# A change to a kernel

A Trainium2 kernel in Tile for eight cores. Each change is traced through the code before it is run; then its result is given, and at the end why.

## The inputs

From the reference program:

~~~python
D_MODEL = 1024
BATCH = 1
SEQ = 512
DEPTH = 2
N_META = 16
C_CONV = D_MODEL
CONV_K = 31
HEAD_DIM = 64
N_HEADS = D_MODEL // (2 * HEAD_DIM)
V_DIM = 2 * HEAD_DIM
Q_W = N_HEADS * 2 * HEAD_DIM
K_W = N_HEADS * 2 * HEAD_DIM
V_W = N_HEADS * V_DIM
GATE_W = 2 * D_MODEL
N_IN = 2 * C_CONV + Q_W + K_W + V_W + GATE_W
SPLITS = (2 * C_CONV, 2 * C_CONV + Q_W, 2 * C_CONV + Q_W + K_W, 2 * C_CONV + Q_W + K_W + V_W)
D_FF = 4 * D_MODEL
ROPE_THETA = 10000.0
BLOCK_Q = 128
NORM_EPS = 1e-6
SUBLN_EPS = 1e-5
kernel_name = 'hybrid_conformer_conv_diff_attn_gated'
_drawn_inputs = setup_float32
def setup_float32(seed: int = 0) -> dict:
    key = jax.random.key(0)
    ks = jax.random.split(key, 20)
    f32 = jnp.float32
    nrm = lambda k, shape, s: jax.random.normal(k, shape, f32) * s
    return {
        'x': nrm(ks[0], (BATCH, SEQ, D_MODEL), 1.0),
        'meta_tokens': nrm(ks[1], (N_META, D_MODEL), 1.0),
        'norm_mix': 1.0 + nrm(ks[2], (DEPTH, D_MODEL), 0.02),
        'w_in': nrm(ks[3], (DEPTH, D_MODEL, N_IN), D_MODEL ** -0.5),
        'b_glu': nrm(ks[4], (DEPTH, 2 * C_CONV), 0.02),
        'conv_w': nrm(ks[5], (DEPTH, CONV_K, C_CONV), CONV_K ** -0.5),
        'conv_b': nrm(ks[6], (DEPTH, C_CONV), 0.02),
        'conv_ln_g': 1.0 + nrm(ks[7], (DEPTH, C_CONV), 0.02),
        'conv_ln_b': nrm(ks[8], (DEPTH, C_CONV), 0.02),
        'w_pw': nrm(ks[9], (DEPTH, C_CONV, D_MODEL), C_CONV ** -0.5),
        'b_pw': nrm(ks[10], (DEPTH, D_MODEL), 0.02),
        'q_norm': 1.0 + nrm(ks[11], (DEPTH, HEAD_DIM), 0.02),
        'k_norm': 1.0 + nrm(ks[12], (DEPTH, HEAD_DIM), 0.02),
        'lambdas': nrm(ks[13], (DEPTH, 4, HEAD_DIM), 0.1),
        'subln': 1.0 + nrm(ks[14], (DEPTH, V_DIM), 0.02),
        'w_o': nrm(ks[15], (DEPTH, D_MODEL, D_MODEL), D_MODEL ** -0.5),
        'norm_mlp': 1.0 + nrm(ks[16], (DEPTH, D_MODEL), 0.02),
        'w_up': nrm(ks[17], (DEPTH, D_MODEL, D_FF), D_MODEL ** -0.5),
        'w_down': nrm(ks[18], (DEPTH, D_FF, D_MODEL), 0.5 * D_FF ** -0.5),
    }
def setup_float32(seed=0):
    import zlib
    import numpy as np
    out = dict(_drawn_inputs(seed))
    spreads = {}
    factors = {'norm_mix': 2.897,
     'b_glu': 5.955,
     'conv_b': 3.32,
     'conv_ln_g': 5.775,
     'conv_ln_b': 6.531,
     'b_pw': 3.861,
     'q_norm': 5.998,
     'k_norm': 7.381,
     'subln': 5.524,
     'norm_mlp': 3.897}
    for name, (base, spread) in spreads.items():
        noise = np.random.default_rng([zlib.crc32(name.encode()), seed]).standard_normal(out[name].shape)
        drawn = base * np.exp(spread * noise) if base else spread * noise
        out[name] = __import__('jax').numpy.asarray(drawn.astype(out[name].dtype))
    for name, factor in factors.items():
        out[name] = (out[name] * factor).astype(out[name].dtype)
    return out
def setup_inputs():
    return {k: jnp.asarray(v).astype(jnp.bfloat16) for k, v in setup_float32(0).items()}
~~~

## The kernel

This version passes the check below. Parts that the changes do not touch are left out, as marked.

~~~python
import math
import ml_dtypes
import numpy as np
import concourse.bass as bass
from concourse import mybir
BF = mybir.dt.bfloat16
F32 = mybir.dt.float32
AF = mybir.ActivationFunctionType
OP = mybir.AluOpType
AX = mybir.AxisListType
ALL = ("core_a", "core_b", "hbm")
GROUPS = [list(range(8))]
DEPTH = 2
D = 1024
TOK = 528
META = 16
NCH = 2
NT = TOK // NCH
BLK = 88
NB = TOK // BLK
BPC = NB // NCH
# ... lines 22 to 26 left out
def input_shard_spec():
    return {
        "x": (None, None, ALL),
        "meta_tokens": (None, ALL),
        "norm_mix": (None, ALL),
        "norm_mlp": (None, ALL),
        "conv_w": (None, None, ALL),
        "conv_b": (None, ALL),
        "conv_ln_g": (None, ALL),
        "conv_ln_b": (None, ALL),
        "w_pw": (None, None, ALL),
        "b_pw": (None, ALL),
        "w_o": (None, None, ALL),
        "w_up": (None, None, ALL),
        "w_down": (None, ALL, None),
    }
def _bf(a):
    return np.asarray(a, dtype=np.float32).astype(ml_dtypes.bfloat16)
def _constants():
    p = np.arange(128)
    inv = 1.0 / (10000.0 ** (np.arange(0, 64, 2, dtype=np.float32) / 64.0))
    ang = np.arange(TOK, dtype=np.float32)[None, :] * inv.astype(np.float32)[p % 32][:, None]
    sign = np.where((p % 64) < 32, -1.0, 1.0)[:, None]
    cs = np.stack([np.cos(ang), np.sin(ang) * sign], axis=1).astype(np.float32)
    partner = (p // 64) * 64 + (p % 64 + 32) % 64
    rot = np.zeros((128, 128), np.float32)
    rot[partner, p] = 1.0
    blk = ((p[:, None] // 64) == (p[None, :] // 64)).astype(np.float32) / 64.0
    mask = np.zeros((128, 128), np.float32)
    q = np.arange(BLK)
    mask[:BLK, :BLK] = np.where(q[None, :] > q[:, None], NEG, 0.0)
    pk = np.concatenate(
        [
            np.eye(128, dtype=np.float32),
            blk,
# ... lines 62 to 89 stand in the diff
        tc.sbuf_pool(name="wts", bufs=1) as wp,
        tc.sbuf_pool(name="xch", bufs=1) as xp,
        tc.sbuf_pool(name="st", bufs=1) as sp,
        tc.sbuf_pool(name="wk", bufs=2) as wk,
        tc.psum_pool(name="acc", bufs=3) as pacc,
        tc.psum_pool(name="pair", bufs=2) as ppair,
        tc.psum_pool(name="tp", bufs=1) as ptp,
    ):
        def acc():
            return pacc.tile([128, 512], F32, name="acc")
        def pair():
            return ppair.tile([128, 2, 512], F32, name="pair")
# ... lines 102 to 181 stand in the diff
        nc.vector.memset(epsc[:, 2:3], SUB_EPS)
        ones8 = cp.tile([8, 2, 128], F32, name="ones8")
        nc.vector.memset(ones8[:, 0, :], 1.0)
        nc.vector.memset(ones8[:, 1, :], EPS / D)
        sel2 = cp.tile([128, 2, 2], BF, name="sel2")
        nc.vector.memset(sel2[:], 0.0)
        nc.vector.memset(sel2[:, 0, 0:1], 1.0)
# ... lines 189 to 221 stand in the diff
            nc.vector.tensor_tensor(
                out=lt[:],
                in0=cwt[:, l, :].rearrange("p (j c) -> p j c", j=4).unsqueeze(2).to_broadcast([32, 4, 4, 32]),
                in1=taps[:, 0:4].unsqueeze(1).unsqueeze(3).to_broadcast([32, 4, 4, 32]),
                op=OP.mult,
            )
            ps = acc()
            for j in range(4):
                nc.tensor.matmul(
                    ps[:, 8 * j : 8 * j + 8],
                    lt[:, j].rearrange("p t c -> p (t c)"),
                    taps[:, 4:12],
                    start=True,
                    stop=True,
                )
            w = cp.tile([128, 4, 8, 32], BF, name=f"wcv{l}")
            nc.vector.tensor_tensor(
                out=w[:],
                in0=ps[:, 0:32].rearrange("p (j m) -> p j m", j=4).unsqueeze(3).to_broadcast([128, 4, 8, 32]),
                in1=eye32.unsqueeze(1).unsqueeze(1).to_broadcast([128, 4, 8, 32]),
                op=OP.mult,
            )
            wcv.append(w)
        def xb(n, shape, dt=BF):
            return xp.tile(shape, dt, name=n)
        C = range(NCH)
        def per_chunk(n, shape, dt=BF):
            bufs = [xb(f"{n}{c}", shape, dt) for c in C]
            shared_bufs.extend(bufs)
            return {(l, c): bufs[c] for l in range(DEPTH) for c in C}
        shared_bufs = []
        e_u = per_chunk("eu", [128, 8, NT])
        aem = [xb(f"aem{c}", [128, 2, 8, NT]) for c in C]
        e_a = {(l, c): aem[c][:, 0] for l in range(DEPTH) for c in C}
        e_m = {(l, c): aem[c][:, 1] for l in range(DEPTH) for c in C}
        shared_bufs.extend(aem)
        e_v = per_chunk("ev", [128, 8, NT])
        e_d = per_chunk("ed", [128, 8, NT])
        s_u = per_chunk("su", [8, NT], F32)
        s_v = per_chunk("sv", [8, NT], F32)
        s_c = per_chunk("sc", [16, NT], F32)
        e_o = {
            c: aem[c][0:BLK].rearrange("p a r f -> p (a r f)")[:, 0 : BPC * D].rearrange(
                "p (b r f) -> p b r f", b=BPC, r=8
            )
            for c in C
        }
        shared = [t[:] for t in shared_bufs]
        n_sends = NCH * (8 * DEPTH + 2)
        with tc.collective(replica_groups=GROUPS, shared_outs=shared, sems=n_sends) as cc:
            free_sems = list(cc.sems)
            def send(dst, src, **pat):
                sem = free_sems.pop(0)
                inc = cc.remote_dma_broadcast_einops(dst, src, remote_sem=sem, **pat)
                cc.wait_inc(sem, inc, acquire=[dst])
            h = sp.tile([128, TOK], F32, name="h")
            padw = 31 + TOK
            abuf = [sp.tile([128, padw + 1], BF, name="abuf")] * DEPTH
            rep = [sp.tile([128, 4, 28 + TOK], BF, name="rep")] * DEPTH
            qkf = [sp.tile([128, 2, TOK], F32, name="qkf")] * DEPTH
            vtok = [sp.tile([BLK, NB, 128], BF, name="vtok")] * DEPTH
            nc.gpsimd.memset(abuf[0][:, 0:31], 0.0)
            def sl(c):
                return slice(c * NT, (c + 1) * NT)
# ... lines 286 to 299 stand in the diff
                nc.tensor.matmul(ps[0:1, 0:NT], onec[:], sq[:], start=True, stop=True)
# ... lines 301 to 306 stand in the diff
                ln = wk.tile([128, NT], F32, name="rln", tag="f1", bufs=6)
                nc.scalar.activation(out=ln[:], in_=ps[:, 0:NT], func=AF.Ln, scale=1.0 / D, bias=epsc[:, 0:1])
                r = wk.tile([128, NT], F32, name="rbc")
                nc.scalar.activation(out=r[:], in_=ln[:], func=AF.Exp, scale=scale_exp)
                return r
            def sigmoid_inplace(z, shape, tag, dt=BF):
                etag, ebufs = ("f1", 6) if len(shape) == 2 else ("f2", 4)
                e = wk.tile(shape, F32, name=f"sge{tag}", tag=etag, bufs=ebufs)
                nc.scalar.activation(out=e[:], in_=z, func=AF.Exp, scale=-1.0)
                nc.scalar.activation(out=e[:], in_=e[:], func=AF.Ln, bias=1.0)
                s = wk.tile(shape, dt, name=f"sgs{tag}")
                nc.scalar.activation(out=s[:], in_=e[:], func=AF.Exp, scale=-1.0)
                return s
            state = {}
            def proj(l, c, s, ps_ap, lo=False):
                srcs = [e_u[l, c]] + ([e_v[l, c]] if lo else [])
                for i, e in enumerate(srcs):
                    for k in range(8):
                        nc.tensor.matmul(
                            ps_ap,
                            win[l][:, s, k, :],
# ... lines 328 to 331 left out
            def stage_glu(l, c):
                r = rstd_bc(s_u[l, c], -0.5)
                state["r", l, c] = r
                pg = acc()
                proj(l, c, 1, pg[:, 0:NT])
                gz = wk.tile([128, NT], BF, name="gz", tag="b1", bufs=8)
                nc.vector.tensor_tensor(out=gz[:], in0=pg[:, 0:NT], in1=r[:], op=OP.mult)
                nc.vector.tensor_scalar(
                    out=gz[:], in0=gz[:], scalar1=col("b_glu", l, 1), scalar2=CLAMP, op0=OP.add, op1=OP.max
                )
                sg = sigmoid_inplace(gz[:], [128, NT], "g")
                pa = acc()
# ... lines 344 to 350 stand in the diff
                    in1=sg[:],
                    op0=OP.add,
                    op1=OP.mult,
                )
                x0, x1 = (0, 28 + NT) if c == 0 else (28 + NT, 28 + TOK)
                w = x1 - x0
                for jj in range(2):
                    pr = pair()
                    for u in range(2):
                        j = 2 * jj + u
                        for t in range(4):
                            nc.tensor.matmul(
                                pr[32 * t : 32 * t + 32, u, 0:w],
                                ident[:, 32 * j : 32 * j + 32],
                                abuf[l][:, x0 + t : x1 + t],
                                start=True,
                                stop=True,
                                tile_position=(0, 32 * t),
                            )
                    dst = rep[l][:, 2 * jj : 2 * jj + 2, x0:x1]
                    if jj == 0:
# ... lines 372 to 377 stand in the diff
                proj(l, c, 2, pqk[:, 0, 0:NT], lo=(l == 0))
                proj(l, c, 3, pqk[:, 1, 0:NT], lo=(l == 0))
                pin = pqk[:, :, 0:NT]
                qkb = wk.tile([128, 2, NT], F32, name="qkb", tag="f2", bufs=4)
                nc.scalar.activation(out=qkb[:], in_=pin, func=AF.Copy)
                sq = wk.tile([128, 2, NT], BF, name="qksq", tag="b2", bufs=3)
                nc.scalar.activation(out=sq[:], in_=pin, func=AF.Square)
                pv = acc()
                proj(l, c, 4, pv[:, 0:NT])
                vT = wk.tile([128, NT], BF, name="vT", tag="b1", bufs=8)
                nc.vector.tensor_tensor(out=vT[:], in0=pv[:, 0:NT], in1=r[:], op=OP.mult)
                prot = pair()
                pss = pair()
                for i in range(2):
                    nc.tensor.matmul(prot[:, i, 0:NT], rotm, qkb[:, i, :], start=True, stop=True)
                for i in range(2):
                    nc.tensor.matmul(pss[:, i, 0:NT], blk64, sq[:, i, :], start=True, stop=False)
                    nc.tensor.matmul(pss[:, i, 0:NT], ones8[:, 1, :], s_u[l, c][:], start=False, stop=True)
                rq = wk.tile([128, 2, NT], F32, name="rqk", tag="f2", bufs=4)
                nc.scalar.activation(out=rq[:], in_=pss[:, :, 0:NT], func=AF.Ln, bias=epsc[:, 1:2])
                nc.scalar.activation(out=rq[:], in_=rq[:], func=AF.Exp, scale=-0.5)
                t1 = wk.tile([128, 2, NT], F32, name="rt1", tag="f2", bufs=4)
                t2 = wk.tile([128, 2, NT], F32, name="rt2", tag="f2", bufs=4)
                for i, n in enumerate(("q_norm", "k_norm")):
                    nc.vector.scalar_tensor_tensor(
                        out=t1[:, i, :],
                        in0=qkb[:, i, :],
                        scalar=col(n, l),
                        in1=cs[:, 0, sl(c)],
                        op0=OP.mult,
                        op1=OP.mult,
                    )
                    nc.vector.scalar_tensor_tensor(
# ... lines 411 to 415 left out
                        op1=OP.mult,
                    )
                nc.vector.tensor_tensor(out=t1[:], in0=t1[:], in1=t2[:], op=OP.add)
                nc.vector.tensor_tensor(out=qkf[l][:, :, sl(c)], in0=t1[:], in1=rq[:], op=OP.mult)
                tv = tpt()
                for b in range(BPC):
                    nc.tensor.transpose(tv[0:BLK, 128 * b : 128 * b + 128], vT[:, BLK * b : BLK * b + BLK], ident)
                nc.vector.tensor_copy(
                    out=vtok[l][:, BPC * c : BPC * c + BPC, :],
                    in_=tv[0:BLK, 0 : 128 * BPC].rearrange("p (b e) -> p b e", b=BPC),
                )
            def stage_gates(l, c):
                r = state["r", l, c]
                gz = wk.tile([128, 2, NT], BF, name="gz2", tag="b2", bufs=3)
                for i in range(2):
                    pg = acc()
                    proj(l, c, 5 + i, pg[:, 0:NT])
                    nc.vector.tensor_tensor(out=gz[:, i, :], in0=pg[:, 0:NT], in1=r[:], op=OP.mult)
                nc.vector.tensor_scalar(out=gz[:], in0=gz[:], scalar1=CLAMP, scalar2=None, op0=OP.max)
                state["sg", l, c] = sigmoid_inplace(gz[:], [128, 2, NT], "ca")
            def stage_conv(l, c):
                pc = acc()
                for m in range(8):
                    for j in range(4):
                        nc.tensor.matmul(
                            pc[32 * j : 32 * j + 32, 0:NT],
                            wcv[l][:, j, m, :],
                            rep[l][:, j, c * NT + 4 * m : c * NT + 4 * m + NT],
                            start=(m == 0),
                            stop=(m == 7),
# ... lines 446 to 452 stand in the diff
                nc.tensor.matmul(ps[0:2, 0:NT], sel2[:, 0, :], cb[:], start=True, stop=False)
                nc.tensor.matmul(ps[0:2, 0:NT], sel2[:, 1, :], cq[:], start=False, stop=True)
                st = wk.tile([2, NT], F32, name="cst", tag="s1", bufs=3)
# ... lines 456 to 472 stand in the diff
                xh = wk.tile([128, NT], BF, name="lnxh", tag="b1", bufs=8)
                nc.vector.tensor_tensor(out=xh[:], in0=xc[:], in1=var[:], op=OP.mult)
                nc.vector.tensor_scalar(
                    out=xh[:], in0=xh[:], scalar1=col("conv_ln_g", l), scalar2=col("conv_ln_b", l), op0=OP.mult, op1=OP.add
                )
                xm = wk.tile([128, NT], BF, name="lnxm", tag="b1", bufs=8)
# ... lines 479 to 486 stand in the diff
                    i = c * BPC + bi
                    nk = BLK * (i + 1)
                    qs = slice(BLK * i, BLK * i + BLK)
                    n0 = min(nk, 440)
                    parts = [(0, n0)] + ([(n0, nk)] if nk > n0 else [])
                    tiles = []
                    for x0, x1 in parts:
                        ps = pair()
                        w = x1 - x0
                        view = ps[0:BLK, :, 0:w]
                        diag = x1 == nk
                        for cm in range(2):
                            hd = slice(64 * cm, 64 * cm + 64)
# ... lines 500 to 502 left out
                        if diag:
                            for cm in range(2):
                                nc.tensor.matmul(
                                    view[:, cm, w - BLK : w],
                                    ident[0:BLK, 0:BLK],
                                    maskb[0:BLK, 0:BLK],
# ... lines 509 to 511 left out
                        tiles.append((x0, x1, view))
                    np_ = len(tiles)
                    mx = wk.tile([BLK, 2, 2], F32, name="mx")
                    for pi, (x0, x1, view) in enumerate(tiles):
                        nc.vector.reduce_max(out=mx[:, pi, :], in_=view, axis=AX.X)
# ... lines 517 to 522 left out
                    for pi, (x0, x1, view) in enumerate(tiles):
                        for cm in range(2):
                            nc.scalar.activation(
# ... lines 526 to 528 left out
                                scale=0.125,
                                bias=nm[:, cm : cm + 1],
# ... lines 531 to 567 left out
                nc.scalar.activation(out=osq[:], in_=po[:, 0:NT], func=AF.Square)
                pm = acc()
                nc.tensor.matmul(pm[:, 0:NT], ones128, osq[:], start=True, stop=True)
                orr = wk.tile([128, NT], F32, name="orr", tag="f1", bufs=6)
                nc.scalar.activation(out=orr[:], in_=pm[:, 0:NT], func=AF.Ln, bias=epsc[:, 2:3])
                nc.scalar.activation(out=orr[:], in_=orr[:], func=AF.Exp, scale=-0.5)
                ma = wk.tile([128, NT], F32, name="ma")
                sg = state["sg", l, c]
                nc.vector.scalar_tensor_tensor(
                    out=ma[:], in0=po[:, 0:NT], scalar=subg[:, l : l + 1], in1=sg[:, 1, :], op0=OP.mult, op1=OP.mult
                )
                nc.vector.tensor_tensor(out=ma[:], in0=ma[:], in1=orr[:], op=OP.mult)
                state["ma", l, c] = ma
            def stage_pw(l, c):
                pp = acc()
                for k in range(8):
                    nc.tensor.matmul(pp[:, 0:NT], wpw[l][:, k, :], e_a[l, c][:, k, :], start=(k == 0), stop=(k == 7))
                sg, ma = state["sg", l, c], state["ma", l, c]
                mc = wk.tile([128, NT], F32, name="mc", tag="f1", bufs=6)
                nc.vector.scalar_tensor_tensor(
                    out=mc[:], in0=pp[:, 0:NT], scalar=col("b_pw", l), in1=sg[:, 0, :], op0=OP.add, op1=OP.mult
                )
                mb = wk.tile([128, NT], BF, name="mb", tag="b1", bufs=8)
                nc.vector.tensor_tensor(out=mb[:], in0=mc[:], in1=ma[:], op=OP.add)
                send(e_m[l, c], mb[:], repeat="R p f -> S p R f")
            def stage_wo(l, c):
                pp = acc()
                for k in range(8):
                    nc.tensor.matmul(pp[:, 0:NT], wo[l][:, k, :], e_m[l, c][:, k, :], start=(k == 0), stop=(k == 7))
                nc.vector.tensor_tensor(out=h[:, sl(c)], in0=pp[:, 0:NT], in1=h[:, sl(c)], op=OP.add)
# ... lines 598 to 603 stand in the diff
                        nc.tensor.matmul(
                            pp[:, 0:NT],
                            wup[l][:, k, 128 * m : 128 * m + 128],
                            e_v[l, c][:, k, :],
                            start=(k == 0),
# ... lines 609 to 615 stand in the diff
                    pp = pair()
                    for u in range(2):
                        for m in range(4):
                            o0 = 128 * (2 * j + u)
                            nc.tensor.matmul(
                                pp[:, u, 0:NT],
                                wdn[l][:, m, o0 : o0 + 128],
                                ff[:, m, :],
                                start=(m == 0),
# ... lines 625 to 634 stand in the diff
                for k in range(8):
                    nc.tensor.matmul(pp[:, 0:NT], ident, e_d[l, c][:, k, :], start=(k == 0), stop=(k == 7))
                t = wk.tile([128, NT], F32, name="dsum", tag="f1", bufs=6)
                nc.vector.tensor_tensor(out=t[:], in0=pp[:, 0:NT], in1=r2[:], op=OP.mult)
                if l + 1 < DEPTH:
                    nc.vector.tensor_tensor(out=h[:, sl(c)], in0=t[:], in1=h[:, sl(c)], op=OP.add)
                    norm_send(l + 1, c, "norm_mix", e_u[l + 1, c], s_u[l + 1, c])
                else:
                    ob = wk.tile([128, NT], BF, name="ob", tag="b1", bufs=8)
                    nc.vector.tensor_tensor(out=ob[:], in0=t[:], in1=h[:, sl(c)], op=OP.add)
                    tv = tpt()
                    for b in range(BPC):
                        nc.tensor.transpose(tv[0:BLK, 128 * b : 128 * b + 128], ob[:, BLK * b : BLK * b + BLK], ident)
                    os_ = wk.tile([BLK, BPC, 128], BF, name="os")
                    nc.vector.tensor_copy(
                        out=os_[:], in_=tv[0:BLK, 0 : 128 * BPC].rearrange("p (b e) -> p b e", b=BPC)
                    )
                    send(e_o[c], os_[:], repeat="R p b f -> S p b R f")
            def stage_out(c):
                if c == 0:
                    nc.sync.dma_start(
                        out=out[0, 0 : BLK - META, :], in_=e_o[0][META:BLK, 0, :, :].rearrange("p r f -> p (r f)")
# ... lines 657 to 659 left out
                    b0 = 0
                t0 = (c * BPC + b0) * BLK - META
                t1 = (c * BPC + BPC) * BLK - META
                nc.scalar.dma_start(
# ... lines 664 to 669 stand in the diff
                    nc.tensor.transpose(
# ... lines 671 to 695 stand in the diff
~~~

## The check

Each version is built for the chip and then run in the instruction-level simulator with its race detector on. The run must end, and the outputs must be finite and agree with the reference within bounds. A version can fail by a data race, a semaphore race, a deadlock, NaN or inf, wrong values, a read of memory that it has not written, or a refusal by the build. The simulator fills memory that was never written with NaN and refuses most reads of bytes that still belong to an earlier tile. Tile gives a tile its slot at its first write; tiles of one tag take their slots in the order in which the code first writes them, while other ready work may be reordered; a deadlock over slots is found when the kernel is built.

## Change 1, to the kernel above

~~~diff
--- before.py
+++ after.py
@@ -62,28 +62,30 @@
             mask,
             np.ones((128, 128), np.float32) / 128.0,
             np.tile(np.eye(32, dtype=np.float32), (4, 1)),
+            np.zeros((128, 12), np.float32),
         ],
         axis=1,
     )
     tau = np.arange(32)
     tsel = (tau[:, None] % 4 == np.arange(4)[None, :]).astype(np.float32)
     msel = (tau[:, None] // 4 == np.arange(8)[None, :]).astype(np.float32)
-    taps = np.concatenate([tsel, msel], axis=1)
-    f = np.zeros((16, 256), np.float32)
-    f[0::2, 0:128] = 1.0 / D
-    f[1::2, 128:256] = 1.0 / D
-    return cs, _bf(pk), _bf(taps), f, rot
+    pk[0:32, 544:556] = np.concatenate([tsel, msel], axis=1)
+    f = np.zeros((128, 256), np.float32)
+    f[0:16:2, 0:128] = 1.0 / D
+    f[1:16:2, 128:256] = 1.0 / D
+    pf = np.concatenate([rot, f, cs.reshape(128, 2 * TOK)], axis=1)
+    return _bf(pk), pf
 def kernel(tc, ins, outs):
     nc = tc.nc
     out = outs[0]
-    cs_np, pk_np, taps_np, f_np, rot_np = _constants()
-    cs_d = nc.inline_tensor(cs_np, name="rope_cs")
+    pk_np, pf_np = _constants()
     pk_d = nc.inline_tensor(pk_np, name="pack_bf")
-    taps_d = nc.inline_tensor(taps_np, name="tap_sel")
-    rot_d = nc.inline_tensor(rot_np, name="rot_f32")
-    f_d = nc.inline_tensor(f_np, name="mean_sel")
-    pid = nc.sync.partition_id()
-    off = pid * 128
+    pf_d = nc.inline_tensor(pf_np, name="pack_f32")
+    sync_dep = mybir.DependencyInfo(mybir.DependencyClass.Sync, mybir.DependencyReason.DATA)
+    def after(inst, ref):
+        tc.add_manual_dep(inst.ins, ref.ins.name, sync_dep, reason="load pacing")
+    off = nc.sync.partition_id() * 128
+    off_act = nc.scalar.partition_id() * 128
     nc.scalar.preload_act_table_set("natural_log_exp_and_others")
     with (
         tc.sbuf_pool(name="const", bufs=1) as cp,
@@ -102,80 +104,70 @@
         def tpt():
             return ptp.tile([128, 1024], BF, name="tp")
         xt = cp.tile([BLK, NB, 128], BF, name="xt")
+        pk = cp.tile([128, 556], BF, name="pk")
+        vec0 = cp.tile([2, 128], BF, name="vec0")
+        xsrc = ins["x"][0, BLK - META :, :].rearrange("(b p) c -> p b c", p=BLK)
         nc.sync.dma_start(out=xt[0:META, 0, :], in_=ins["meta_tokens"][:, :])
+        nc.scalar.dma_start(out=xt[:, 1:BPC, :], in_=xsrc[:, 0 : BPC - 1, :])
         nc.sync.dma_start(out=xt[META:BLK, 0, :], in_=ins["x"][0, 0 : BLK - META, :])
-        nc.scalar.dma_start(
-            out=xt[:, 1:NB, :],
-            in_=ins["x"][0, BLK - META :, :].rearrange("(b p) c -> p b c", p=BLK),
-        )
-        pk = cp.tile([128, 544], BF, name="pk")
-        nc.scalar.dma_start(out=pk[:], in_=pk_d[:, :])
+        nc.scalar.dma_start(out=pk[:, 0:128], in_=pk_d[:, 0:128])
+        nc.gpsimd.dma_start(out=vec0[:], in_=ins["norm_mix"][:, :])
+        nc.scalar.dma_start(out=xt[:, BPC:NB, :], in_=xsrc[:, BPC - 1 :, :])
         ident = pk[:, 0:128]
         blk64 = pk[:, 128:256]
         maskb = pk[:, 256:384]
         ones128 = pk[:, 384:512]
         eye32 = pk[:, 512:544]
-        vec = cp.tile([64, 128], BF, name="vec")
+        taps = pk[0:32, 544:556]
+        SEC_ORDER = [1, 0, 3, 2, 4, 5, 6]
+        win = [wp.tile([128, 7, 8, 128], BF, name=f"win{l}") for l in range(DEPTH)]
+        wpw = [wp.tile([128, 8, 128], BF, name=f"wpw{l}") for l in range(DEPTH)]
+        wo = [wp.tile([128, 8, 128], BF, name=f"wo{l}") for l in range(DEPTH)]
+        wup = [wp.tile([128, 8, 512], BF, name=f"wup{l}") for l in range(DEPTH)]
+        wdn = [wp.tile([128, 4, 1024], BF, name=f"wdn{l}") for l in range(DEPTH)]
+        def load_win(l, secs, ref=None):
+            src = ins["w_in"][l].rearrange("(k p) (s c) -> p s k c", p=128, s=7)
+            for s in secs:
+                d = nc.sync.dma_start(out=win[l][:, s], in_=src[:, s, :, bass.ds(off, 128)])
+                if ref is not None:
+                    after(d, ref)
+        def load_sq(l, ref):
+            for t, n in ((wpw, "w_pw"), (wo, "w_o")):
+                after(nc.sync.dma_start(out=t[l][:], in_=ins[n][l].rearrange("(k p) c -> p k c", p=128)), ref)
+        def load_ff(l, t, n, ref):
+            src = ins[n][l].rearrange("(k p) c -> p k c", p=128)
+            step = src.shape[1] // 2
+            for u in range(2):
+                ks = slice(u * step, u * step + step)
+                after(nc.sync.dma_start(out=t[l][:, ks, :], in_=src[:, ks, :]), ref)
+        load_win(0, SEC_ORDER[0:2])
+        vec = cp.tile([32, 128], BF, name="vec")
         nc.gpsimd.memset(vec[:], 0.0)
-        names = ["norm_mix", "norm_mlp", "conv_b", "conv_ln_g", "conv_ln_b", "b_pw", "subln"]
-        col_of = {}
-        row = 0
-        for n in names:
-            nc.sync.dma_start(out=vec[row : row + 2, :], in_=ins[n][:, :])
-            col_of[n] = row
-            row += 2
-        nc.sync.dma_start(
-            out=vec[row : row + 4, :],
-            in_=ins["b_glu"].rearrange("l (s c) -> (l s) c", s=2)[:, bass.ds(off, 128)],
+        col_of = {"b_glu": 0}
+        nc.scalar.dma_start(
+            out=vec[0:4, :],
+            in_=ins["b_glu"].rearrange("l (s c) -> (l s) c", s=2)[:, bass.ds(off_act, 128)],
         )
-        col_of["b_glu"] = row
-        row += 4
-        for n in ("q_norm", "k_norm"):
-            for h in range(2):
-                nc.scalar.dma_start(out=vec[row : row + 2, 64 * h : 64 * h + 64], in_=ins[n][:, :])
+        row = 4
+        for n in ["norm_mlp", "conv_b", "conv_ln_g", "conv_ln_b", "b_pw", "subln"]:
+            nc.scalar.dma_start(out=vec[row : row + 2, :], in_=ins[n][:, :])
             col_of[n] = row
             row += 2
         for n in ("q_norm", "k_norm"):
-            for h in range(2):
-                for u in range(2):
-                    nc.scalar.dma_start(
-                        out=vec[row : row + 2, 64 * h + 32 * u : 64 * h + 32 * u + 32],
-                        in_=ins[n][:, 32 * (1 - u) : 32 * (1 - u) + 32],
-                    )
-            col_of[n + "_p"] = row
+            nc.scalar.dma_start(
+                out=vec[row : row + 2, :].rearrange("r (h d) -> r h d", h=2),
+                in_=ins[n][:, :].unsqueeze(1).to_broadcast([DEPTH, 2, 64]),
+            )
+            col_of[n] = row
             row += 2
-        win, wpw, wo, wup, wdn = [], [], [], [], []
-        SEC_ORDER = [1, 0, 3, 2, 4, 5, 6]
-        for l in range(DEPTH):
-            wi = wp.tile([128, 7, 8, 128], BF, name=f"win{l}")
-            src = ins["w_in"][l].rearrange("(k p) (s c) -> p s k c", p=128, s=7)
-            for s in SEC_ORDER:
-                nc.sync.dma_start(out=wi[:, s], in_=src[:, s, :, bass.ds(off, 128)])
-            a = wp.tile([128, 8, 128], BF, name=f"wpw{l}")
-            nc.sync.dma_start(out=a[:], in_=ins["w_pw"][l].rearrange("(k p) c -> p k c", p=128))
-            b = wp.tile([128, 8, 128], BF, name=f"wo{l}")
-            nc.sync.dma_start(out=b[:], in_=ins["w_o"][l].rearrange("(k p) c -> p k c", p=128))
-            u = wp.tile([128, 8, 512], BF, name=f"wup{l}")
-            nc.sync.dma_start(out=u[:], in_=ins["w_up"][l].rearrange("(k p) c -> p k c", p=128))
-            dn = wp.tile([128, 4, 1024], BF, name=f"wdn{l}")
-            nc.sync.dma_start(out=dn[:], in_=ins["w_down"][l].rearrange("(k p) c -> p k c", p=128))
-            win.append(wi), wpw.append(a), wo.append(b), wup.append(u), wdn.append(dn)
-        rotm = cp.tile([128, 128], F32, name="rotm")
-        nc.scalar.dma_start(out=rotm[:], in_=rot_d[:, :])
-        cs = cp.tile([128, 2, TOK], F32, name="cs")
-        nc.scalar.dma_start(out=cs[:], in_=cs_d[:, :, :])
-        taps = cp.tile([32, 12], BF, name="taps")
-        nc.scalar.dma_start(out=taps[:], in_=taps_d[:, :])
-        fsel = cp.tile([16, 256], F32, name="fsel")
-        nc.scalar.dma_start(out=fsel[:], in_=f_d[:, :])
+        nc.scalar.dma_start(out=pk[:, 128:556], in_=pk_d[:, 128:556])
+        pf = cp.tile([128, 384 + 2 * TOK], F32, name="pf")
+        rotm = pf[:, 0:128]
+        fsel = pf[0:16, 128:384]
+        cs = pf[:, 384:].rearrange("p (a t) -> p a t", a=2)
         lamt = cp.tile([128, DEPTH, 4, 64], BF, name="lamt")
-        nc.scalar.dma_start(
-            out=lamt[:].rearrange("p l f d -> p (l f d)"),
-            in_=ins["lambdas"].rearrange("l f d -> (l f d)").unsqueeze(0).to_broadcast([128, DEPTH * 256]),
-        )
         cwt = cp.tile([32, DEPTH, 128], BF, name="cwt")
         nc.gpsimd.memset(cwt[:], 0.0)
-        nc.scalar.dma_start(out=cwt[1:32, :, :], in_=ins["conv_w"].rearrange("l t c -> t l c"))
         epsc = cp.tile([128, 3], F32, name="epsc")
         nc.vector.memset(epsc[:, 0:1], EPS)
         nc.vector.memset(epsc[:, 1:2], EPS * EPS)
@@ -189,33 +181,49 @@
         nc.vector.memset(sel2[:, 1, 1:2], 1.0)
         onec = cp.tile([128, 1], BF, name="onec")
         nc.vector.memset(onec[:], 1.0)
-        vps = tpt()
-        nc.tensor.transpose(vps[:, 0:64], vec[:], ident[0:64, 0:64])
-        cols = cp.tile([128, 64], F32, name="cols")
-        nc.vector.tensor_copy(out=cols[:], in_=vps[:, 0:64])
+        cols0 = cp.tile([128, 2], F32, name="cols0")
+        vps0 = tpt()
+        nc.tensor.transpose(vps0[:, 0:2], vec0[:], ident[0:2, 0:2])
+        nc.vector.tensor_copy(out=cols0[:], in_=vps0[:, 0:2])
+        cols = cp.tile([128, 32], F32, name="cols")
+        colsp = cp.tile([128, 4], F32, name="colsp")
         def col(n, l, i=0):
+            if n == "norm_mix":
+                return cols0[:, l : l + 1]
+            if n.endswith("_p"):
+                i0 = col_of[n[:-2]] - col_of["q_norm"] + l
+                return colsp[:, i0 : i0 + 1]
             base = col_of[n]
             idx = base + 2 * l + i if n == "b_glu" else base + l
             return cols[:, idx : idx + 1]
         subg = cp.tile([128, DEPTH], F32, name="subg")
-        lam_init = [0.8 - 0.6 * math.exp(-0.3 * l) for l in range(DEPTH)]
-        for l in range(DEPTH):
-            nc.vector.tensor_scalar(
-                out=subg[:, l : l + 1], in0=col("subln", l), scalar1=1.0 - lam_init[l], scalar2=None, op0=OP.mult
-            )
-        lprod = cp.tile([128, DEPTH * 2, 64], F32, name="lprod")
-        lv = lamt[:].rearrange("p l (h two) d -> p (l h) two d", two=2)
-        nc.vector.tensor_tensor(out=lprod[:], in0=lv[:, :, 0, :], in1=lv[:, :, 1, :], op=OP.mult)
-        lsum = cp.tile([128, DEPTH * 2], F32, name="lsum")
-        nc.vector.reduce_sum(out=lsum[:], in_=lprod[:], axis=AX.X)
-        lex = cp.tile([128, DEPTH, 2], F32, name="lex")
-        nc.scalar.activation(out=lex[:].rearrange("p l h -> p (l h)"), in_=lsum[:], func=AF.Exp)
         nlam = cp.tile([128, DEPTH], F32, name="nlam")
-        nc.vector.tensor_tensor(out=nlam[:], in0=lex[:, :, 1], in1=lex[:, :, 0], op=OP.subtract)
-        for l in range(DEPTH):
-            nc.vector.tensor_scalar(
-                out=nlam[:, l : l + 1], in0=nlam[:, l : l + 1], scalar1=-lam_init[l], scalar2=None, op0=OP.add
-            )
+        def column_consts():
+            vps = tpt()
+            nc.tensor.transpose(vps[:, 0:32], vec[:], ident[0:32, 0:32])
+            nc.vector.tensor_copy(out=cols[:], in_=vps[:, 0:32])
+        def lambda_consts():
+            q0 = col_of["q_norm"]
+            pp = acc()
+            nc.tensor.matmul(pp[:, 0:4], rotm, cols[:, q0 : q0 + 4], start=True, stop=True)
+            nc.vector.tensor_copy(out=colsp[:], in_=pp[:, 0:4])
+            lam_init = [0.8 - 0.6 * math.exp(-0.3 * l) for l in range(DEPTH)]
+            for l in range(DEPTH):
+                nc.vector.tensor_scalar(
+                    out=subg[:, l : l + 1], in0=col("subln", l), scalar1=1.0 - lam_init[l], scalar2=None, op0=OP.mult
+                )
+            lprod = cp.tile([128, DEPTH * 2, 64], F32, name="lprod")
+            lv = lamt[:].rearrange("p l (h two) d -> p (l h) two d", two=2)
+            nc.vector.tensor_tensor(out=lprod[:], in0=lv[:, :, 0, :], in1=lv[:, :, 1, :], op=OP.mult)
+            lsum = cp.tile([128, DEPTH * 2], F32, name="lsum")
+            nc.vector.reduce_sum(out=lsum[:], in_=lprod[:], axis=AX.X)
+            lex = cp.tile([128, DEPTH, 2], F32, name="lex")
+            nc.scalar.activation(out=lex[:].rearrange("p l h -> p (l h)"), in_=lsum[:], func=AF.Exp)
+            nc.vector.tensor_tensor(out=nlam[:], in0=lex[:, :, 1], in1=lex[:, :, 0], op=OP.subtract)
+            for l in range(DEPTH):
+                nc.vector.tensor_scalar(
+                    out=nlam[:, l : l + 1], in0=nlam[:, l : l + 1], scalar1=-lam_init[l], scalar2=None, op0=OP.add
+                )
         wcv = []
         def layer_consts(l):
             lt = wk.tile([32, 4, 4, 32], BF, name="cvl")
@@ -286,14 +294,13 @@
             def norm_send(l, c, gname, dst, sdst, lo=None):
                 hs = h[:, sl(c)]
                 hb = wk.tile([128, NT], BF, name="hb", tag="b1", bufs=8)
-                nc.scalar.activation(out=hb[:], in_=hs, func=AF.Copy, scale=col(gname, l))
+                last = nc.scalar.activation(out=hb[:], in_=hs, func=AF.Copy, scale=col(gname, l))
                 send(dst[:], hb[:], repeat="R p f -> S p R f")
                 if lo is not None:
                     hl = wk.tile([128, NT], BF, name="hl", tag="b1", bufs=8)
-                    nc.vector.scalar_tensor_tensor(
+                    last_lo = nc.vector.scalar_tensor_tensor(
                         out=hl[:], in0=hs, scalar=col(gname, l), in1=hb[:], op0=OP.mult, op1=OP.subtract
                     )
-                    send(lo[:], hl[:], repeat="R p f -> S p R f")
                 sq = wk.tile([128, NT], BF, name="hsq", tag="b1", bufs=8)
                 nc.scalar.activation(out=sq[:], in_=hs, func=AF.Square)
                 ps = acc()
@@ -301,6 +308,9 @@
                 st = wk.tile([1, NT], F32, name="hst", tag="s1", bufs=3)
                 nc.vector.tensor_copy(out=st[:], in_=ps[0:1, 0:NT])
                 send(sdst[:], st[:], repeat="R p f -> S (R p) f")
+                if lo is None:
+                    return last
+                return last, last_lo, lambda: send(lo[:], hl[:], repeat="R p f -> S p R f")
             def rstd_bc(sstat, scale_exp):
                 ps = acc()
                 nc.tensor.matmul(ps[:, 0:NT], ones8[:, 0, :], sstat[:], start=True, stop=True)
@@ -344,7 +354,7 @@
                 proj(l, c, 0, pa[:, 0:NT])
                 za = wk.tile([128, NT], F32, name="za", tag="f1", bufs=6)
                 nc.vector.tensor_tensor(out=za[:], in0=pa[:, 0:NT], in1=r[:], op=OP.mult)
-                nc.vector.scalar_tensor_tensor(
+                last = nc.vector.scalar_tensor_tensor(
                     out=abuf[l][:, 31 + c * NT : 31 + (c + 1) * NT],
                     in0=za[:],
                     scalar=col("b_glu", l, 0),
@@ -372,6 +382,7 @@
                         nc.scalar.activation(out=dst, in_=pr[:, :, 0:w], func=AF.Copy)
                     else:
                         nc.vector.tensor_copy(out=dst, in_=pr[:, :, 0:w])
+                return last
             def stage_qkv(l, c):
                 r = state["r", l, c]
                 pqk = pair()
@@ -446,7 +457,7 @@
                             tile_position=(0, 32 * j),
                         )
                 cb = wk.tile([128, NT], BF, name="cvb")
-                nc.scalar.activation(out=cb[:], in_=pc[:, 0:NT], func=AF.Identity, bias=col("conv_b", l))
+                last = nc.scalar.activation(out=cb[:], in_=pc[:, 0:NT], func=AF.Identity, bias=col("conv_b", l))
                 cq = wk.tile([128, NT], BF, name="cvq", tag="b1", bufs=8)
                 nc.vector.tensor_tensor(out=cq[:], in0=cb[:], in1=cb[:], op=OP.mult)
                 ps = acc()
@@ -456,17 +467,19 @@
                 nc.vector.tensor_copy(out=st[:], in_=ps[0:2, 0:NT])
                 send(s_c[l, c][:], st[:], repeat="R p f -> S (R p) f")
                 state["cb", l, c] = cb
+                return last
             def stage_ln(l, c):
                 cb = state["cb", l, c]
-                pm = pair()
-                nc.tensor.matmul(pm[:, 0, 0:NT], fsel[:, 0:128], s_c[l, c][:], start=True, stop=True)
-                nc.tensor.matmul(pm[:, 1, 0:NT], fsel[:, 128:256], s_c[l, c][:], start=True, stop=True)
+                pm0 = acc()
+                nc.tensor.matmul(pm0[:, 0:NT], fsel[:, 0:128], s_c[l, c][:], start=True, stop=True)
+                pm1 = acc()
+                nc.tensor.matmul(pm1[:, 0:NT], fsel[:, 128:256], s_c[l, c][:], start=True, stop=True)
                 m2 = wk.tile([128, NT], F32, name="lnm2", tag="f1", bufs=6)
-                nc.scalar.activation(out=m2[:], in_=pm[:, 0, 0:NT], func=AF.Square)
+                nc.scalar.activation(out=m2[:], in_=pm0[:, 0:NT], func=AF.Square)
                 xc = wk.tile([128, NT], F32, name="lnxc", tag="f1", bufs=6)
-                nc.vector.tensor_tensor(out=xc[:], in0=cb[:], in1=pm[:, 0, 0:NT], op=OP.subtract)
+                nc.vector.tensor_tensor(out=xc[:], in0=cb[:], in1=pm0[:, 0:NT], op=OP.subtract)
                 var = wk.tile([128, NT], F32, name="lnvar", tag="f1", bufs=6)
-                nc.vector.tensor_tensor(out=var[:], in0=pm[:, 1, 0:NT], in1=m2[:], op=OP.subtract)
+                nc.vector.tensor_tensor(out=var[:], in0=pm1[:, 0:NT], in1=m2[:], op=OP.subtract)
                 nc.vector.tensor_scalar(out=var[:], in0=var[:], scalar1=0.0, scalar2=None, op0=OP.max)
                 nc.scalar.activation(out=var[:], in_=var[:], func=AF.Ln, bias=epsc[:, 0:1])
                 nc.scalar.activation(out=var[:], in_=var[:], func=AF.Exp, scale=-0.5)
@@ -479,8 +492,9 @@
                 nc.vector.tensor_scalar(out=xm[:], in0=xh[:], scalar1=CLAMP, scalar2=None, op0=OP.max)
                 sg = sigmoid_inplace(xm[:], [128, NT], "ln")
                 a2 = wk.tile([128, NT], BF, name="lna2", tag="b1", bufs=8)
-                nc.vector.tensor_tensor(out=a2[:], in0=xh[:], in1=sg[:], op=OP.mult)
+                last = nc.vector.tensor_tensor(out=a2[:], in0=xh[:], in1=sg[:], op=OP.mult)
                 send(e_a[l, c], a2[:], repeat="R p f -> S p R f")
+                return last
             def stage_attn(l, c):
                 po = acc()
                 for bi in range(BPC):
@@ -598,6 +612,7 @@
                 norm_send(l, c, "norm_mlp", e_v[l, c], s_v[l, c])
             def stage_mlp(l, c):
                 ff = wk.tile([128, 4, NT], BF, name="ff")
+                marks = []
                 for m in range(4):
                     pp = acc()
                     for k in range(8):
@@ -609,7 +624,7 @@
                             stop=(k == 7),
                         )
                     rl = wk.tile([128, NT], F32, name="rl", tag="f1", bufs=6)
-                    nc.scalar.activation(out=rl[:], in_=pp[:, 0:NT], func=AF.Relu)
+                    marks.append(nc.scalar.activation(out=rl[:], in_=pp[:, 0:NT], func=AF.Relu))
                     nc.vector.tensor_tensor(out=ff[:, m, :], in0=rl[:], in1=rl[:], op=OP.mult)
                 dn = wk.tile([128, 8, NT], BF, name="dnp", tag="dnp", bufs=2)
                 for j in range(4):
@@ -625,10 +640,13 @@
                                 stop=(m == 3),
                             )
                     if j % 2 == 0:
-                        nc.scalar.activation(out=dn[:, 2 * j : 2 * j + 2, :], in_=pp[:, :, 0:NT], func=AF.Copy)
+                        marks.append(
+                            nc.scalar.activation(out=dn[:, 2 * j : 2 * j + 2, :], in_=pp[:, :, 0:NT], func=AF.Copy)
+                        )
                     else:
                         nc.vector.tensor_copy(out=dn[:, 2 * j : 2 * j + 2, :], in_=pp[:, :, 0:NT])
                 send(e_d[l, c][:], dn[:], rearrange="R p S f -> S p R f")
+                return marks
             def stage_sum(l, c):
                 r2 = rstd_bc(s_v[l, c], -1.0)
                 pp = acc()
@@ -664,6 +682,7 @@
                     out=out[0, t0:t1, :].rearrange("(b p) f -> p b f", p=BLK),
                     in_=e_o[c][:, b0:BPC, :, :].rearrange("p b r f -> p b (r f)"),
                 )
+            firsts = []
             for c in range(NCH):
                 tx = tpt()
                 for b in range(BPC):
@@ -671,25 +690,47 @@
                         tx[:, BLK * b : BLK * b + BLK], xt[:, c * BPC + b, :], ident[0:BLK, 0:BLK]
                     )
                 nc.vector.tensor_copy(out=h[:, sl(c)], in_=tx[:, 0:NT])
-                norm_send(0, c, "norm_mix", e_u[0, c], s_u[0, c], lo=e_v[0, c])
-            for l in range(DEPTH):
-                layer_consts(l)
+                firsts.append(norm_send(0, c, "norm_mix", e_u[0, c], s_u[0, c], lo=e_v[0, c]))
+            hb1, hl1, _ = firsts[1]
+            load_win(0, SEC_ORDER[2:4], hb1)
+            for f in firsts:
+                f[2]()
+            column_consts()
+            after(nc.scalar.dma_start(out=pf[:], in_=pf_d[:, :]), hl1)
+            load_win(0, SEC_ORDER[4:7], hl1)
+            after(
+                nc.scalar.dma_start(
+                    out=lamt[:].rearrange("p l f d -> p (l f d)"),
+                    in_=ins["lambdas"].rearrange("l f d -> (l f d)").unsqueeze(0).to_broadcast([128, DEPTH * 256]),
+                ),
+                hl1,
+            )
+            after(nc.scalar.dma_start(out=cwt[1:32, :, :], in_=ins["conv_w"].rearrange("l t c -> t l c")), hl1)
             for l in range(DEPTH):
                 for c in C:
-                    stage_glu(l, c)
+                    glu_i = stage_glu(l, c)
+                    if l == 0 and c == 0:
+                        lambda_consts()
+                        for i in range(DEPTH):
+                            layer_consts(i)
+                    if c == 0:
+                        load_sq(l, glu_i)
                     stage_qkv(l, c)
                     stage_gates(l, c)
-                    stage_conv(l, c)
-                for c in C:
-                    stage_ln(l, c)
+                    cv = stage_conv(l, c)
+                    ln_i = stage_ln(l, c)
+                    if c == 0:
+                        load_ff(l, wup, "w_up", cv)
+                        load_ff(l, wdn, "w_down", ln_i)
                     stage_attn(l, c)
-                for c in C:
                     stage_pw(l, c)
-                for c in C:
                     stage_wo(l, c)
-                for c in C:
-                    stage_mlp(l, c)
-                for c in C:
+                    m_i = stage_mlp(l, c)
+                    if l == 0:
+                        if c == 0:
+                            load_win(1, SEC_ORDER[0:2], m_i[0])
+                            load_win(1, SEC_ORDER[2:4], m_i[2])
+                            load_win(1, SEC_ORDER[4:7], m_i[4])
                     stage_sum(l, c)
             for c in C:
                 stage_out(c)
~~~

### Trace

1. Hunks, in order.
 - `_constants`: taps move into `pk` columns 544:556. `rot`, `f` and `cs` join in `pf`, 1440 columns.
 - Kernel head: `after`, which adds Sync edges, and `off_act`.
 - Loads: `xt` in four pieces, `pk` in two, new `vec0`, `vec` cut to 32 rows, and `load_win`, `load_sq`, `load_ff` helpers.
 - Columns: `cols0`, `cols`, `colsp`; `column_consts` and `lambda_consts` become functions.
 - `norm_send`: returns instructions and defers the `lo` send.
 - Stages return marker instructions; `stage_ln` uses two `acc` tiles instead of one `pair`.
 - Main loop: paced loads, and all stages of one chunk run before the next chunk.

2. Packed constants. The widths are 4·128 + 32 = 544, plus 12 zeros gives 556, and the assignment fills 544:556 for rows 0:32. `taps = pk[0:32, 544:556]` reads exactly that. In `pf`, rot is 0:128, f is 128:384, and cs is 384:1440, as 384 + 2·528 = 1440. `f[0:16:2]` and `f[1:16:2]` reproduce the old even and odd rows, and `fsel = pf[0:16, 128:384]` reads them. `cs` was (128, 2, TOK), so the rearrange with a=2 restores it.

3. Token loads. `xsrc` has 512 − 72 = 440 rows, five blocks of 88. `xt[:, 1:3]` takes blocks 0:2 and `xt[:, 3:6]` takes blocks 2:5. Block 0 gets 16 meta rows and 72 rows of x. All six blocks are written once.

4. Column rows. `b_glu` is 0:4, then six names occupy 4:16, `q_norm` is 16:18 and `k_norm` is 18:20. The memset covers all 32 rows, so the transpose meets no unwritten bytes. `col("b_glu", l, i)` gives 2l + i, matching `"l (s c) -> (l s) c"`. `norm_mix` has its own `vec0`, and `cols0[:, l:l+1]` serves both l=0 and the l=1 call from `stage_sum`.
 The transposes write 2 and 32 bf16 elements per partition. The Trainium skill's PSUM page says a 2-byte transpose writes pairs as words; even counts from offset 0 place each element correctly.

5. Are the `_p` columns the same as the removed loads? The old rows swapped the 32-halves in each 64. The new matmul gives out[p] = Σ rot[k,p]·cols[k] = cols[partner(p)], and partner adds 32 modulo 64 within the half. `cols[:, 16:20]` holds q0, q1, k0, k1; `i0` is 16 + l − 16 = l for q and 2 + l for k. The operands are F32 in SBUF, the output is one `acc` bank. A selection by 0 and 1 preserves the bf16-valued entries. Equal.

6. First readers. Of the columns, `norm_send(0, …)` needs `cols0` only, written by the copy of `vps0`. `column_consts()` precedes `stage_glu`, which reads `b_glu`. `lambda_consts()` and both `layer_consts` come after the first `stage_glu` but before `stage_qkv`, `stage_conv` and `stage_attn`, the readers of `colsp`, `wcv`, `subg` and `nlam`. `pf`, `lamt` and `cwt` loads are written in code before those. No reader comes first.

7. Weight loads. For layer 0, sections 1,0 load at the start, 3,2 after `hb1`, and 4,5,6 after `hl1`; `SEC_ORDER` is exhausted. `load_sq` precedes `stage_pw`. `load_ff` uses step 4 of 8 for `wup` and step 2 of 4 for `wdn`, so both halves are covered before `stage_mlp`. Layer 1 win loads sit in l=0, c=0. `marks` has four Relu entries plus copies for j=0 and j=2, six in all, so `m_i[4]` exists. Every section is loaded once.

8. Could a paced DMA block its queue for ever? The sync queue stalls on `hb1`, `hl1`, `glu_i`, `cv`, `ln_i` and then `m_i`, each an instruction already written in the code when its DMA is added. The scalar loads wait on `hl1`, a VectorE instruction needing only `hb` and `h`, from earlier work. Every edge points backwards, so the code order itself is a valid schedule on every core, and the cores run the same one. No cycle forms.

9. Semaphores. Per chunk, layer 0 sends u, s_u, lo, s_c, a, m, v, s_v, d = 9, then 2 for the next u and s_u. Layer 1 sends s_c, a, m, v, s_v, d = 6, plus the output: 18 in all. Two chunks give 36 = 2·(16+2). The list neither runs short nor repeats, and each send has its own semaphore. Deferring `lo` alters pop order identically on all cores.

10. Slots for the deferred send. Tag `b1` has 8 slots; `hb`, `hl`, `sq` for two chunks use 6. Both `hl` are sent before `stage_glu` takes more. The `tp` slot passes vps0, tx, tx, vps, each copied out before the next. In `stage_ln`, `pm0` and `pm1` take two of three `acc` slots and each is read before `po` and later tiles must reuse it. Each VectorE operation there has just one PSUM input. Both ScalarE and VectorE read the `pm0` bank, a pair Tile serializes.

11. Does the chunk-serial order break attention or convolution? With c=0, keys reach 88·3 = 264, all of chunk 0. Convolution chunk 0 reads `rep` up to 28 + 264 = 292, exactly `x1`, and the copies read `abuf` up to 295 = 31 + 264. For c=1, chunk 0 of layer 0 still stands in `qkf`, `vtok` and `abuf`, because layer 1 begins after both chunks in code; Tile's tracking keeps those write-after-read edges.

12. Can a peer overwrite a shared buffer early?
 - `e_u[1,c]` leaves a peer after it has my `e_d[0,c]`, which follows my pw, attention and gates, the last readers of `e_u[0,c]` and of `s_u` in `stage_qkv`.
 - `e_v` at norm_mlp needs my `e_m[0,c]`, which follows the q and k projections that read `lo`.
 - `s_v[1,c]` and `e_d[1,c]` need my layer 1 traffic, which follows `stage_sum(0,c)`.
 - `s_c[1,c]` follows my `e_u[1,c]`, long after `stage_ln(0,c)`.
 - `e_o[c]` covers 3072 of aem's 4224 elements; it needs my `e_d[1,c]`, after pw and wo read both halves.
 Each chain stays within one chunk, so dropping the stage-wise interleave removes no link.

13. Space. `pf` replaces 512 + 4224 + 1024 bytes with 5760, the same; the other additions are a few hundred bytes. Left-out lines of attention are unchanged and do not enter the argument.

14. Weighing. No fault was found. The riskiest new access is the early reuse of `e_u`, `e_v` and `aem` under chunk-serial order, closed by `cc.wait_inc(sem, inc, acquire=[dst])` along each chunk's chain. The residual doubt lies in how the Sync edges are accepted by the builder. The forecast is a pass.

Verdict before the run: it passes the check (chance of passing: 83 in 100).

### Result

The version passed the check.

## Why change 1 passed

A near version read memory that it had not written, or went out of bounds:

~~~text
concourse.bass_interp.WorkerFailure: Worker process crashed during simulation: 2 (exit code 1), 3 (exit code 1), 4 (exit code 1), 5 (exit code 1), 6 (exit code 1), 7 (exit code 1), 8 (exit code 1)
Worker 2 raised RuntimeError: Attempt to read data for sbuf tensor wup0_138 (id: 15) accessed memory that's uninitialized
(The other workers' errors are in this exception's `raised`, and on stderr.)
~~~

From that version to this one:

~~~diff
--- before.py
+++ after.py
@@ -135,8 +135,8 @@
             for t, n in ((wpw, "w_pw"), (wo, "w_o")):
                 after(nc.sync.dma_start(out=t[l][:], in_=ins[n][l].rearrange("(k p) c -> p k c", p=128)), ref)
-        def load_ff(l, t, n, ref, parts):
+        def load_ff(l, t, n, ref):
             src = ins[n][l].rearrange("(k p) c -> p k c", p=128)
             step = src.shape[1] // 2
-            for u in parts:
+            for u in range(2):
                 ks = slice(u * step, u * step + step)
                 after(nc.sync.dma_start(out=t[l][:, ks, :], in_=src[:, ks, :]), ref)
@@ -719,7 +719,8 @@
                     stage_gates(l, c)
                     cv = stage_conv(l, c)
-                    load_ff(l, wup, "w_up", cv, [c])
                     ln_i = stage_ln(l, c)
-                    load_ff(l, wdn, "w_down", ln_i, [c])
+                    if c == 0:
+                        load_ff(l, wup, "w_up", cv)
+                        load_ff(l, wdn, "w_down", ln_i)
                     stage_attn(l, c)
                     stage_pw(l, c)
~~~

The likeliest place to break was the chunk-serial order. In it `stage_mlp(0, 0)` is written before `stage_glu(0, 1)` and every later stage of chunk 1, so every weight it reads must be loaded whole by a load written no later than the c == 0 trip. `stage_mlp` reads `wup[l][:, k, 128 * m : 128 * m + 128]` for all eight k, and `wdn[l][:, m, o0 : o0 + 128]` for all four m. Here `if c == 0:` calls `load_ff(l, wup, "w_up", cv)` and `load_ff(l, wdn, "w_down", ln_i)`, and `for u in range(2)` covers k 0:4 and 4:8, then m 0:2 and 2:4.

The near version passed `[c]` as the parts, so at c == 0 only k 0:4 of `wup` and m 0:2 of `wdn` were loaded. The other halves came in the c == 1 trip, written after chunk 0's matmuls in code. Tile orders a read after writes that precede it in the code, so nothing made those matmuls wait. The message names `wup0_138` as uninitialized, which fits the k = 4 matmul of the first MLP; that exact instruction is likely, as the message gives only the tensor. `wdn` had the same fault in its lines; the run ended before it could be reported.

The deciding rule, that a matmul's read needs its bytes written earlier in the code, rests on the code and the message.

On a chip. No chip run of this version is shown, and a pass in the simulator leaves that open.

The trace in hindsight. Step 7 decided it: "both halves are covered before `stage_mlp`", for `wup` in steps of 4 of 8 and `wdn` in 2 of 4.

Step 9 counts right: 9 + 2 + 6 + 1 output = 18 sends per chunk. Two wordings are inexact. In step 8, `hl1` needs more than `hb` and `h`: it also reads `cols0` through `scalar=col(gname, l)`, which is written earlier too. In step 12, pw and attention do not read `e_u`; `proj` reads it in `stage_glu`, `stage_qkv` and `stage_gates`, and pw and attention depend on those results, so the chain holds.

Step 13 set left-out attention lines aside. The pass settles, for the simulator, step 14's doubt about the Sync edges being accepted and the early reuse of `e_u`, `e_v` and `aem`.

To carry over. When a loop is turned from stage by stage to chunk by chunk and weight loads are split or moved into it, check that the first trip's loads cover every slice the first trip's matmuls read.
